# A change to a kernel

A Trainium2 kernel in raw Bass. Each change is traced through the code before it is run; then its result is given, and at the end why.

## The inputs

From the reference program:

~~~python
D_MODEL = 1024
BATCH = 1
SEQ = 1024
DEPTH = 1
D_SSM = 512
SSM_GROUP = 16
N_SSM_GROUPS = D_SSM // SSM_GROUP
SSM_STATE = 64
D_ATTN = D_MODEL - D_SSM
HEAD_DIM = 64
N_Q_HEADS = D_ATTN // HEAD_DIM
N_KV_HEADS = 2
Q_PER_KV = N_Q_HEADS // N_KV_HEADS
KV_DIM = N_KV_HEADS * HEAD_DIM
D_IN = D_SSM + D_ATTN + 2 * KV_DIM
WINDOW = 128
BLOCK = 128
N_BUCKETS = 32
MAX_DISTANCE = 128
D_FF = 2816
CONV_WIDTH = 3
N_MOD = 6
EPS = 1e-6
NEG_INF = -1e30
GRID_W = 64
CTX_LEN = 256
HG_DK = 128
HG_WIDTH = D_MODEL // 2
HG_HEADS = HG_WIDTH // HG_DK
HG_CHUNK = 64
SC_WIDTH = D_MODEL // 4
SC_TAPS = 3
SG_WIDTH = D_MODEL // 4
SG_HEADS = 4
SG_HEAD_DIM = SG_WIDTH // SG_HEADS
SG_CHUNK = 128
MIX_WIDTH = HG_WIDTH + SC_WIDTH + SG_WIDTH
HG_STATE_COLS = 3 * HG_WIDTH
IN_COLS = 5 * HG_WIDTH + 3 * SC_WIDTH + 2 * SG_WIDTH
ALPHA = (2 * DEPTH) ** 0.25
BETA = (8 * DEPTH) ** -0.25
TINY = 1e-30
O_Q = 3 * HG_WIDTH
O_G = 4 * HG_WIDTH
O_SC = 5 * HG_WIDTH
O_SG = O_SC + 3 * SC_WIDTH
def setup_inputs(seed=0):
    out = dict(first_inputs(seed))
    for name, value in second_inputs(seed + 1).items():
        if name != "x":
            out[name + "_2"] = value
    return out
def setup_inputs(seed=0):
    import zlib
    import numpy as np
    out = dict(_drawn_inputs(seed))
    spreads = {}
    factors = {'norm1_w': 3.841,
     'lam_re': 64.0,
     'lam_im': 29.76,
     'log_dt': 35.008,
     'ssm_b_re': 41.672,
     'ssm_b_im': 42.84,
     'ssm_c_re': 43.432,
     'ssm_c_im': 40.272,
     'b_glu': 8.0,
     'q_norm_w': 8.0,
     'k_norm_w': 8.0,
     'sinks': 173.711,
     'out_norm_ssm': 4.94,
     'out_norm_attn': 5.012,
     'norm2_w': 3.887,
     'conv_b': 8.0,
     'ctx_2': 85.911,
     'c_ctx_2': 5.48,
     'hg_norm_g_2': 2.819,
     'sg_ln_g_2': 2.716}
    for name, (base, spread) in spreads.items():
        noise = np.random.default_rng([zlib.crc32(name.encode()), seed]).standard_normal(out[name].shape)
        drawn = base * np.exp(spread * noise) if base else spread * noise
        out[name] = jnp.asarray(drawn.astype(out[name].dtype))
    for name, factor in factors.items():
        out[name] = (out[name] * factor).astype(out[name].dtype)
    return out
~~~

## The kernel

This version passes the check below. Parts that the changes do not touch are left out, as marked.

~~~python
import math
from contextlib import ExitStack
import numpy as np
import concourse.bass as bass
from concourse import mybir
F32 = mybir.dt.float32
BF16 = mybir.dt.bfloat16
I32 = mybir.dt.int32
U32 = mybir.dt.uint32
ALU = mybir.AluOpType
ACT = mybir.ActivationFunctionType
AX = mybir.AxisListType
P = 128
T = 1024
HALF = 512
D = 1024
KD = D // P
EPS = 1e-6
D_SSM, SSM_GROUP, N_GROUPS, SSM_STATE = 512, 16, 32, 64
U_TILES = D_SSM // P
S_TILES = N_GROUPS * SSM_STATE // P
SPU = S_TILES // U_TILES
HEAD_DIM, N_Q, N_KV = 64, 8, 2
# ... lines 24 to 27 left out
WINDOW = 128
# ... lines 29 to 32 left out
FT = D_FF // P
TAB = 32
GRID_W = 64
GRID_H = T // GRID_W
CTX = 256
TT = CTX + T
HG_DK, HG_HEADS, HG_WIDTH = 128, 4, 512
SC_WIDTH, SG_WIDTH, SG_HEADS, SG_HD = 256, 256, 4, 64
IN2 = 5 * HG_WIDTH + 3 * SC_WIDTH + 2 * SG_WIDTH
O_Q, O_G, O_SC = 3 * HG_WIDTH, 4 * HG_WIDTH, 5 * HG_WIDTH
# ... lines 43 to 47 left out
NCH = TT // CHUNK
CCH = CTX // CHUNK
# ... lines 50 to 55 left out
RB = 384
# ... lines 57 to 80 left out
class Kernel:
    def __init__(self, nc, ins, out, ctx):
        self.nc, self.ins, self.out, self.ctx = nc, ins, out, ctx
# ... lines 84 to 86 left out
        self.ident = self.sb("ident", [P, P])
        self.ones = self.sb("ones", [P, P])
        self.halves = self.sb("halves", [P, P])
        self.mod1 = self.sb("mod1", [P, 6, KD])
        self.mod2 = self.sb("mod2", [P, 6, KD, 2])
        self.gain = self.sb("gain", [P, 2, KD])
        self.cact = self.sb("cact", [P, 3, KD])
        self.xT = self.sb("xT", [P, KD, T])
# ... lines 95 to 104 left out
        self.ps = ctx.enter_context(nc.psum_tensor("ps", [P, 8, HALF], F32))
        self.mod_loaded = [self.sem(f"mod_loaded{i}") for i in range(2)]
        self.stage_ctx, self.stage_sems = ExitStack(), []
    def sb(self, name, shape, dt=F32):
        return self.ctx.enter_context(self.nc.sbuf_tensor(name, shape, dt))
    def sem(self, name):
        self.n_sems += 1
        s = self.stage_ctx.enter_context(self.nc.semaphore(f"{name}_{self.n_sems}"))
        self.stage_sems.append(s)
        return s
# ... lines 115 to 117 left out
            def _(sp):
                for s in self.stage_sems:
                    sp.sem_clear(s)
        self.stage_ctx.close()
        self.stage_ctx, self.stage_sems = ExitStack(), []
    def col(self, name, i=0, n=1):
        r = ROW_OF[name] + i
        return self.vec[:, r:r + n]
    def ar(self, at, *shape):
        n = int(np.prod(shape))
        assert at + n <= ARENA, (at, n)
        v = self.arena[:, at:at + n]
        names = "abcd"[:len(shape)]
        if len(shape) == 1:
            return v
        return v.rearrange(f"p ({' '.join(names)}) -> p {' '.join(names)}",
                           **{x: s for x, s in zip(names, shape)})
PASSES = ((0, 0), (0, 1), (1, 0))
def split_matmuls(pe, outs, lhs, rhs, n_k, start=True, stop=True, before=None):
    for kt in range(n_k):
# ... lines 138 to 144 left out
class WeightStream:
    def __init__(self, k, sources, used, raw_at, split_at, n_k=KD, width=P, whole=(), n_raw=2):
        self.sources, self.used, self.n_k, self.width, self.whole = sources, used, n_k, width, whole
        self.n_raw = n_raw
        self.exact = k.ar(split_at, 2, n_k, width)
        self.arrived = [16 * sum(len(x) for x in sources[n % n_raw:n + 1:n_raw]) for n in range(len(sources))]
        self.raw = k.ar(raw_at, n_raw, n_k, width)
        self.parts = k.ar(split_at, 2, n_k, width).rearrange("p a k n -> p (a k n)").bitcast(BF16)\
            .rearrange("p (r s k n) -> p r s k n", r=2, s=2, k=n_k)
        self.loaded = [k.sem(f"weights_in{i}") for i in range(n_raw)]
        self.hi_done, self.lo_done = map(k.sem, ("hi_done", "lo_done"))
# ... lines 156 to 168 left out
    def lo(self, dve, n):
        dve.wait_ge(self.hi_done, n + 1)
        if n in self.whole:
            if n >= 1:
                dve.wait_ge(self.lo_done, n)
            dve.sem_inc(self.lo_done, 1)
# ... lines 175 to 181 left out
def chained(eng, sem, start=0):
    count = [start]
    def link(instruction):
        count[0] += 1
        instruction.then_inc(sem, 1)
        eng.wait_ge(sem, count[0])
    return link
def stage_load(k):
    nc, ins = k.nc, k.ins
    raw = k.ar(0, N_VT, P)
    x_rows = k.ar(N_VT * P, T // P, D)
    rows_in, x_in, made, turned, copied = map(k.sem, ("rows_in", "x_in", "made", "turned", "copied"))
    def row_view(name, n):
        a = ins[name]
        flat = a.rearrange(" ".join("abcd"[:len(a.shape)]) + " -> (" + " ".join("abcd"[:len(a.shape)]) + ")")
        return flat
    loads = []
    for name, n in VECTORS:
        flat, at, done = row_view(name, n), ROW_OF[name], 0
        while done < n:
            m = min(n - done, P - (at + done) % P)
            tile, row = divmod(at + done, P)
            if name in ("q_norm_w", "k_norm_w"):
                for half in range(2):
                    loads.append((raw[row:row + 1, tile, half * HEAD_DIM:(half + 1) * HEAD_DIM],
                                  flat.rearrange("(a b) -> a b", a=1)))
            else:
                loads.append((raw[row:row + m, tile, :],
# ... lines 210 to 212 left out
    with nc.Block() as block:
        @block.sync
        def _(sp):
            for t in range(T // P):
# ... lines 217 to 224 stand in the diff
            pool.memset(k.ones[:, :], 1.0).then_inc(made, 1)
            pool.memset(k.eps[:, :], EPS).then_inc(made, 1)
            pool.memset(k.halves[:, :], 0.0).then_inc(made, 1)
            pool.wait_ge(made, 4)
            pool.affine_select(out=k.ident[:, :], in_=k.ident[:, :], compare_op=ALU.not_equal, fill=1.0,
# ... lines 230 to 234 left out
        def _(act):
            for dst, src in loads:
                act.dma_start(dst, src).then_inc(rows_in, 16)
        @block.tensor
        def _(pe):
            pe.wait_ge(made, 7)
            pe.wait_ge(rows_in, 16 * len(loads))
            for v in range(N_VT):
                n = min(P, N_ROWS - v * P)
                last = pe.transpose(k.ps[:, v // 4, (v % 4) * P:(v % 4) * P + n],
                                    raw[0:n, v, :], k.ident[0:n, 0:n])
            last.then_inc(turned, 1)
            pe.wait_ge(x_in, 16 * (T // P))
            unit = 0
            for f in range(KD):
                for g in groups:
                    if unit >= 6:
                        pe.wait_ge(copied, unit - 6 + 1 + 1)
                    bank = 2 + unit % 6
                    for n, t in enumerate(g):
                        last = pe.transpose(k.ps[:, bank, n * P:(n + 1) * P],
                                            x_rows[:, t, f * P:(f + 1) * P], k.ident[:, :])
                    last.then_inc(turned, 1)
                    unit += 1
        @block.vector
        def _(dve):
            dve.wait_ge(turned, 1)
            dve.tensor_copy(k.vec[:, 0:min(N_ROWS, 4 * P)], k.ps[:, 0, 0:min(N_ROWS, 4 * P)])
            dve.tensor_copy(k.vec[:, 4 * P:N_ROWS], k.ps[:, 1, 0:N_ROWS - 4 * P]).then_inc(copied, 1)
            for unit in range(2 * KD):
                f, g = divmod(unit, 2)
# ... lines 266 to 331 stand in the diff
        self.k, self.gain_index, self.src, self.dst, self.tiles, self.width = k, gain_index, src, dst, tiles, width
        self.shift, self.weight, self.scale, self.centre, self.split = shift, weight, scale, centre, split
        self.halves = [(a, min(a + HALF, tokens)) for a in range(0, tokens, HALF)]
        self.sq = k.ar(tmp_at, 4, HALF)
        self.rstd = k.ar(tmp_at + 2 * T, T)
        self.mean = k.ar(tmp_at + 3 * T, T)
        (self.sqd, self.used, self.normed, self.meaned, self.centred, self.v_ord, self.logged, self.rooted, self.hi_done,
         self.final, self.ready) = map(k.sem, ("sqd", "used", "normed", "meaned", "centred", "v_ord", "logged", "rooted",
                                               "hi_done", "final", "norm_ready"))
    def steps(self):
        return [(n, a, b, t) for n, (a, b) in enumerate(self.halves) for t in range(self.tiles)]
# ... lines 343 to 345 left out
    def pe(self, pe):
        k = self.k
        if self.centre:
            for n, a, b, t in self.steps():
                last = pe.matmul(self.sum_bank(2 + n), k.ones[:, :], self.src(t)[:, a:b], start=t == 0,
# ... lines 351 to 353 left out
        for i, (n, a, b, t) in enumerate(self.steps()):
# ... lines 355 to 357 left out
    def act_squares(self, act):
        for i, (n, a, b, t) in enumerate(self.steps()):
# ... lines 360 to 363 left out
            act.activation(self.sq[:, i % 4, 0:b - a], (self.dst if self.centre else self.src)(t)[:, a:b], ACT.Square)\
               .then_inc(self.sqd, 1)
    def act_root(self, act, n):
        a, b = self.halves[n]
        act.wait_ge(self.used, (n + 1) * self.tiles)
        act.activation(self.rstd[:, a:b], self.sum_bank(n), ACT.Ln, bias=self.k.eps[:, 0:1], scale=1.0 / self.width)\
# ... lines 370 to 418 left out
        def _(pe):
            norm.pe(pe)
        @block.scalar
        def _(act):
            norm.act_squares(act)
            norm.act_finish(act)
        @block.vector
        def _(dve):
            norm.dve_centre(dve)
            norm.dve_finish(dve)
# ... lines 429 to 439 left out
def stream_units(k, pe, stream, units, rhs, made, read, wait_parts=None):
# ... lines 441 to 463 left out
def stage_project(k):
    norm = norm1(k)
    nc, ins = k.nc, k.ins
# ... lines 467 to 469 left out
    made, read, v_made = map(k.sem, ("made", "read", "v_made"))
# ... lines 471 to 485 left out
        def _(sp):
            for n in range(units + 1):
                stream.load(sp, n)
# ... lines 489 to 502 left out
        def _(act):
            norm.act_squares(act)
            stream.hi(act, 0)
            stream.hi(act, 1)
            norm.act_finish(act)
            for n in range(2, units + 1):
                stream.hi(act, n)
# ... lines 510 to 524 left out
def stage_qk_norm(k):
# ... lines 526 to 529 left out
    sqd, summed, stat, root, v_ord = map(k.sem, ("sqd", "summed", "stat", "root", "v_ord"))
    with nc.Block() as block:
        @block.scalar
        def _(act):
            for n, (x, _) in enumerate(tiles):
                if n >= 2:
                    act.wait_ge(summed, n - 1)
                act.activation(sq[:, n % 2, :], x, ACT.Square).then_inc(sqd, 1)
                act.wait_ge(stat, n + 1)
                act.activation(rstd[:, n % 2, :], rstd[:, n % 2, :], ACT.Sqrt).then_inc(root, 1)
        @block.tensor
        def _(pe):
            for n in range(len(tiles)):
                pe.wait_ge(sqd, n + 1)
                if n >= 4:
                    pe.wait_ge(stat, n - 3)
                for half in range(2):
                    last = pe.matmul(k.ps[:, 2 * (n % 4) + half, :], k.halves[:, :],
                                     sq[:, n % 2, half * HALF:(half + 1) * HALF], start=True, stop=True)
                last.then_inc(summed, 1)
        @block.vector
        def _(dve):
            link = chained(dve, v_ord)
            for n, (x, w) in enumerate(tiles):
                r = rstd[:, n % 2, :]
                dve.wait_ge(summed, n + 1)
                dve.tensor_scalar(r, pair(k, n), 1.0 / HEAD_DIM, EPS, ALU.mult, ALU.add).then_inc(stat, 1)
                dve.wait_ge(root, n + 1)
                link(dve.reciprocal(r, r))
                link(dve.scalar_tensor_tensor(x, x, k.col(w), r, ALU.mult, ALU.mult))
A_Y = 0
A_BIAS = A_FREE
A_ATT = A_BIAS + N_Q * 2 * WINDOW
def stage_bias(k):
    nc, ins = k.nc, k.ins
    bias = k.ar(A_BIAS, N_Q, 2 * WINDOW)
    table, sel, rows = k.ar(A_ATT, N_Q), k.ar(A_ATT + 8, RB), k.ar(A_ATT + 8 + RB, RB)
# ... lines 567 to 570 left out
    loaded, ones_set, made, copied, stored, flip_set, fetched = map(
        k.sem, ("loaded", "ones_set", "made", "copied", "stored", "flip_set", "fetched"))
    with nc.Block() as block:
        @block.gpsimd
        def _(pool):
            pool.memset(flip, 0.0).then_inc(flip_set, 1)
            pool.wait_ge(flip_set, 1)
            pool.affine_select(out=flip, in_=flip, compare_op=ALU.not_equal, fill=1.0, base=1 - P,
                               pattern=[[1, P]], channel_multiplier=1).then_inc(flip_set, 1)
        @block.vector
        def _(dve):
            dve.memset(table[N_BUCKETS:N_BUCKETS + 1, :], 1.0).then_inc(ones_set, 1)
            dve.wait_ge(made, 1)
            dve.tensor_copy(rows[0:N_Q, :], k.ps[0:N_Q, 0, 0:RB]).then_inc(copied, 1)
            dve.wait_ge(made, 2)
            dve.tensor_copy(k.sink[:, :], k.ps[:, 1, 0:N_Q])
            dve.wait_ge(made, 3)
            dve.tensor_copy(bias.rearrange("p a b -> p (a b)"), k.ps[:, 2:6, :].rearrange("p b n -> p (b n)"))
# ... lines 589 to 602 left out
        def _(sp):
            sp.dma_start(table[0:N_BUCKETS, :], ins["rel_bias"]).then_inc(loaded, 16)
            sp.dma_start(sel[0:N_BUCKETS + 1, :], ins["bucket_sel"]).then_inc(loaded, 16)
            sp.dma_start(sink_row[0:1, :], ins["sinks"]).then_inc(loaded, 16)
            sp.wait_ge(copied, 1)
            sp.dma_start(rows_dram, rows[0:N_Q, :]).then_inc(stored, 16)
            sp.wait_ge(stored, 16)
            for h in range(N_Q):
                window = bass.AP(k.rows_dram, h * RB, [[1, P], [1, 2 * WINDOW]])
                sp.dma_start(mirrored[:, h, :], window).then_inc(fetched, 16)
def stage_attention(k):
    nc = k.nc
    q, kk, v = k.ar(A_Q, A_TILES, T), k.ar(A_K, N_KV, T), k.ar(A_V, NB, KV_DIM)
    bias = k.ar(A_BIAS, N_Q, 2 * WINDOW)
# ... lines 617 to 623 left out
    scored, softmaxed, turned, turned_read, mixed, mixed_read, maxed, exped, v_ord, sink_exp = map(
        k.sem, ("scored", "softmaxed", "turned", "turned_read", "mixed", "mixed_read", "maxed", "exped",
# ... lines 626 to 628 left out
    with nc.Block() as block:
        @block.tensor
        def _(pe):
            def scores(i):
# ... lines 633 to 636 left out
                for j in range(2):
                    h = 2 * t + j
                    rows = slice(64 * j, 64 * j + 64)
# ... lines 640 to 642 left out
            def mix(i):
# ... lines 644 to 652 left out
                last.then_inc(turned, 1)
# ... lines 654 to 670 left out
        def _(act):
            for i, (n, t) in enumerate(units):
                k0, nk = keys(n)
                act.wait_ge(maxed, i + 1)
                for j in range(2):
                    act.activation(probs[:, i % 2, j, 0:nk], logits[:, i % 2, j, 0:nk], ACT.Exp,
                                   bias=small[:, 1, j:j + 1], accum_out=small[:, 2, j:j + 1])
                    last = act.activation(small[:, 3, j:j + 1], k.sink[:, 2 * t + j:2 * t + j + 1], ACT.Exp,
                                          bias=small[:, 1, j:j + 1])
                last.then_inc(exped, 1)
                act.wait_ge(turned, i + 1)
                act.activation(probs_t[:, i % 2, :, :] if nk > P else probs_t[:, i % 2, 0:4:2, :],
                               k.ps[:, 4 + i % 2, :].rearrange("p (a b) -> p a b", b=P) if nk > P else
                               k.ps[:, 4 + i % 2, :].rearrange("p (a b) -> p a b", b=P)[:, 0:4:2, :],
                               ACT.Copy).then_inc(turned_read, 1)
# ... lines 686 to 715 left out
H_BT, H_CT = 0, 2 * S_TILES * P
# ... lines 717 to 721 left out
A_OUT = A_Z + 4 * T
A_S = A_OUT + 4 * T
# ... lines 724 to 748 left out
def stage_ssm_params(k):
    nc, ins = k.nc, k.ins
    h = views_hT(k)
    bt, ct = h(H_BT, 2, S_TILES, P), h(H_CT, 2, S_TILES, P)
# ... lines 753 to 759 left out
    loaded, made, spread, wide, turned, copied, v_ord, b_ord = map(
        k.sem, ("loaded", "made", "spread", "wide", "turned", "copied", "v_ord", "b_ord"))
    s = lambda i: small[:, i, :]
    (LR, DT, TH, N, R, X2, SN, CS, SIN, CM1, COS, MAG, AIM, AM1, DEN, FR, FI, T1, T2) = range(19)
    k.mag = s(MAG)
    k.powers = small[:, 19:19 + 10, :]
    k.tab, k.bt, k.ct = tab, bt, ct
    k.neg_powers = k.ssm_neg[:, :, :]
    lam_re, lam_im = k.col("lam_re", 0, S_TILES), k.col("lam_im", 0, S_TILES)
    with nc.Block() as block:
        @block.sync
        def _(sp):
            sp.dma_start(ldt[0:2, :], ins["log_dt"].rearrange("o (t k) -> (o k) t", k=2),
                         allow_slow_non_contiguous=True).then_inc(loaded, 16)
            for c, name in enumerate(("ssm_b_re", "ssm_b_im")):
                for half in range(2):
                    sp.dma_start(b_raw[64 * half:64 * half + 64, c],
                                 ins[name].rearrange("o (t k) p h -> (o k) p t h", k=2)[half]).then_inc(loaded, 16)
            for c, name in enumerate(("ssm_c_re", "ssm_c_im")):
                sp.dma_start(c_raw[:, c], ins[name].rearrange("o (j g) h p -> (o g h) j p", g=8)).then_inc(loaded, 16)
# ... lines 780 to 796 left out
        def _(pe):
# ... lines 798 to 801 left out
            for n in range(16):
                c, g = divmod(n % 8, 4)
                if n >= 7:
                    pe.wait_ge(copied, n - 6)
# ... lines 806 to 808 left out
                last.then_inc(turned, 1)
        @block.scalar
        def _(act):
            for n in range(16):
                c, g = divmod(n % 8, 4)
                act.wait_ge(turned, n + 1)
                act.activation((bt if n < 8 else ct)[:, c, 4 * g:4 * g + 4, :].rearrange("p a b -> p (a b)"),
                               k.ps[:, 1 + n % 7, :], ACT.Copy).then_inc(copied, 1)
        @block.vector
        def _(dve):
# ... lines 819 to 870 left out
            for c in range(2):
                for g in range(2):
                    rows = slice(64 * g, 64 * g + 64)
# ... lines 874 to 877 left out
            for c in range(2):
                for i in range(SPU):
                    for g in range(2):
                        m = row_mask[:, 2 * i + g:2 * i + g + 1]
                        link(ts(c_wide[:, c, i:S_TILES:SPU, 64 * g:64 * g + 64], c_raw[:, c],
                                m, 1.0 if c == 0 else -1.0, ALU.mult, ALU.mult))
            dve.sem_inc(wide, 1)
# ... lines 885 to 913 left out
def stage_ssm(k):
    nc = k.nc
    u = k.ar(A_U, U_TILES, T)
    tables, m_in, z, m_out, st = (k.ar(A_W, 3, 2, T), k.ar(A_IN, 4, T), k.ar(A_Z, 2, 2, T), k.ar(A_OUT, 4, T),
                                  k.ar(A_S, 2, 2, T))
    bu_made, in_done, in_added, scanned, out_done, out_added, y_made, y_sum, scaled, level, seeded, half_out = map(
        k.sem, ("bu_made", "in_done", "in_added", "scanned", "out_done", "out_added", "y_made",
                "y_sum", "scaled", "level", "seeded", "half_out"))
# ... lines 922 to 930 stand in the diff
                if i >= 1:
                    pe.wait_ge(in_done, 2 * i)
                for c in range(2):
                    for half in range(2):
                        last = pe.matmul(k.ps[:, 2 * c + half, :], k.bt[:, c, i, :],
                                         u[:, i // SPU, half * HALF:(half + 1) * HALF], start=True, stop=True)
                last.then_inc(bu_made, 1)
# ... lines 938 to 948 stand in the diff
                last.then_inc(y_made, 1)
            inputs(0)
            inputs(1)
            for i in range(N):
# ... lines 953 to 958 stand in the diff
                act.wait_ge(y_sum, j + 1)
                act.activation(u[:, j, :], u[:, j, :], ACT.Gelu_apprx_tanh)
            def table_level(i, l):
                w, n = tables[:, i % 3], POWERS[l]
                if l == 0:
                    if i >= 3:
                        act.wait_ge(out_done, i - 2)
                    act.activation(w[:, :, 0:TAB], k.tab[:, :, i, :], ACT.Copy).then_inc(seeded, 1)
# ... lines 967 to 969 left out
                act.activation(w[:, :, n:2 * n], w[:, :, 0:n], ACT.Copy,
                               scale=k.powers[:, 2 * l, i:i + 1]).then_inc(scaled, 1)
            for i in range(N):
                for l in range(L):
# ... lines 974 to 979 stand in the diff
            def table_level(i, l):
                if i >= N:
                    return
                w, n = tables[:, i % 3], POWERS[l]
# ... lines 984 to 988 left out
            def rotate_in(i):
                if i >= N:
# ... lines 991 to 1011 left out
                dve.tensor_tensor(m_out[:, 1, :], zz[:, 1, :], w[:, 1, :], ALU.mult).then_inc(half_out, 1)
                table_level(i + 2, 3)
                dve.tensor_tensor(m_out[:, 2, :], zz[:, 1, :], w[:, 0, :], ALU.mult)
                dve.tensor_tensor(m_out[:, 3, :], zz[:, 0, :], w[:, 1, :], ALU.mult).then_inc(out_done, 1)
# ... lines 1016 to 1022 stand in the diff
                    table_level(i, l)
                if i == 0:
                    rotate_in(0)
            for i in range(N):
                scan(i, 0)
                table_level(i + 2, 0)
                scan(i, 1)
                table_level(i + 2, 1)
                rotate_in(i + 1)
# ... lines 1032 to 1040 stand in the diff
                if i >= 2:
                    pool.wait_ge(out_done, i - 1)
                pool.wait_ge(in_done, 2 * i + 1)
                pool.tensor_tensor(z[:, i % 2, 0, :], m_in[:, 0, :], m_in[:, 1, :], ALU.add).then_inc(in_added, 1)
                pool.wait_ge(in_done, 2 * i + 2)
                pool.tensor_tensor(z[:, i % 2, 1, :], m_in[:, 2, :], m_in[:, 3, :], ALU.subtract).then_inc(in_added, 1)
            add_in(0)
            for i in range(N):
                if i + 1 < N:
# ... lines 1050 to 1057 left out
def split_tiles(k, act, dve, n, src, part, hi_done, lo_done):
    for t in range(n):
        if act is not None:
            act.activation(part(0, t), src(t), ACT.Copy).then_inc(hi_done, 1)
        else:
            dve.wait_ge(hi_done, t + 1)
            dve.tensor_tensor(part(1, t), src(t), part(0, t), ALU.subtract).then_inc(lo_done, 1)
def stage_glu(k):
    nc, ins = k.nc, k.ins
# ... lines 1067 to 1069 left out
    made, gated, z_hi, z_lo = map(k.sem, ("made", "gated", "z_hi", "z_lo"))
    src = ins["w_glu"].rearrange("o (k p) n -> p (o k) n", p=P)
    stream = WeightStream(k, [[src[:, :, n * P:(n + 1) * P]] for n in range(U_TILES)], made,
                          A_WG + 2 * U_TILES * D_SSM + U_TILES * T, A_WG, n_k=U_TILES)
    with nc.Block() as block:
        @block.sync
        def _(sp):
            for n in range(U_TILES):
                stream.load(sp, n)
        @block.tensor
        def _(pe):
            pe.wait_ge(z_lo, U_TILES)
            stream_units(k, pe, stream, U_TILES, lambda s, kt, half: zs(s, kt)[:, half * HALF:(half + 1) * HALF],
                         made, None)
        @block.scalar
        def _(act):
            split_tiles(k, act, None, U_TILES, lambda t: z[:, t, :], zs, z_hi, z_lo)
            for n in range(U_TILES):
                stream.hi(act, n)
                if n >= 1:
                    act.wait_ge(made, n)
                    act.activation(gate[:, n - 1, :], pair(k, n - 1), ACT.Sigmoid, bias=k.col("b_glu", n - 1)).then_inc(gated, 1)
            act.wait_ge(made, U_TILES)
            act.activation(gate[:, U_TILES - 1, :], pair(k, U_TILES - 1), ACT.Sigmoid,
                           bias=k.col("b_glu", U_TILES - 1)).then_inc(gated, 1)
        @block.vector
        def _(dve):
            split_tiles(k, None, dve, U_TILES, lambda t: z[:, t, :], zs, z_hi, z_lo)
            for n in range(U_TILES):
                stream.lo(dve, n)
            for n in range(U_TILES):
                dve.wait_ge(gated, n + 1)
                dve.tensor_tensor(z[:, n, :], z[:, n, :], gate[:, n, :], ALU.mult)
# ... lines 1103 to 1109 left out
def stage_out_projection(k, name, gate, residual_scale=None, src_at=None):
    nc, ins = k.nc, k.ins
    parts = lambda s, t: k.hT[:, s, t, 0:T]
    src = ins[name].rearrange("o (k p) n -> p (o k) n", p=P)
    made, read, v_ord, mix_hi, mix_lo = map(k.sem, ("made", "read", "v_ord", "mix_hi", "mix_lo"))
# ... lines 1115 to 1117 left out
        def _(sp):
            for n in range(KD):
                stream.load(sp, n)
        @block.tensor
        def _(pe):
            if src_at is not None:
                pe.wait_ge(mix_lo, KD)
            stream_units(k, pe, stream, KD, lambda s, kt, half: parts(s, kt)[:, half * HALF:(half + 1) * HALF], made, read)
        @block.scalar
        def _(act):
            if src_at is not None:
                split_tiles(k, act, None, KD, lambda t: k.ar(src_at, KD, T)[:, t, :], parts, mix_hi, mix_lo)
            for n in range(KD):
                stream.hi(act, n)
# ... lines 1132 to 1150 left out
def ffn_up(k, w_name, n_taps, convolve, finish, norm):
    nc, ins = k.nc, k.ins
# ... lines 1153 to 1156 left out
    src = ins[w_name].rearrange("o (k p) (s j n) -> j s p (o k) n", p=P, s=2, n=P)
    loaded, hi, lo, made, centre, conved, acted, g_hi, done = (
        [k.sem(f"{name}{b}") for b in range(2)] for name in
        ("loaded", "hi", "lo", "made", "centre", "conved", "acted", "g_hi", "done"))
    v_ord = k.sem("v_ord")
# ... lines 1162 to 1164 left out
    with nc.Block() as block:
        @block.sync
        def _(sp):
            with sp.Fori(0, FT // 2) as i:
                for b in range(2):
                    sp.wait_ge(lo[1 - b], i + 1)
                    for s in range(2):
                        sp.dma_start(raw[:, s], src[2 * i + b, s]).then_inc(loaded[b], 16)
        @block.tensor
        def _(pe):
            pe.sem_inc(made[0], 1)
            pe.sem_inc(made[1], 1)
# ... lines 1177 to 1193 left out
        def _(act):
            def split_hi(i, b):
                act.wait_ge(loaded[b], i * 32 + 32)
                act.wait_ge(made[b], i + 1)
                act.activation(w[:, b, :, 0], raw, ACT.Copy).then_inc(hi[b], 1)
            def unit(i, b):
# ... lines 1200 to 1206 left out
                act.activation(g[:, 0, 2 * i + b, :], c[0], ACT.Copy).then_inc(g_hi[b], 1)
# ... lines 1208 to 1219 left out
        def _(dve):
# ... lines 1221 to 1232 left out
            dve.sem_inc(done[0], 1)
            dve.sem_inc(done[1], 1)
            dve.sem_inc(lo[1], 1)
# ... lines 1236 to 1246 left out
def ffn_down(k, w_name, gate, residual_scale):
    nc, ins = k.nc, k.ins
# ... lines 1249 to 1252 left out
    src = ins[w_name].rearrange("o (k p) (m n) -> m p (o k) n", p=P, n=P)
    loaded, hi, lo, made, done, scaled = (
        [k.sem(f"{name}{b}") for b in range(2)] for name in ("loaded", "hi", "lo", "made", "done", "scaled"))
    with nc.Block() as block:
        @block.sync
        def _(sp):
            with sp.Fori(0, KD // 2) as i:
                for b in range(2):
                    sp.wait_ge(lo[1 - b], i + 1)
                    sp.dma_start(raw, src[2 * i + b]).then_inc(loaded[b], 16)
        @block.tensor
        def _(pe):
            pe.sem_inc(made[0], 1)
            pe.sem_inc(made[1], 1)
# ... lines 1267 to 1275 left out
        def _(act):
            with act.Fori(0, KD // 2) as i:
                for b in range(2):
                    act.wait_ge(loaded[b], i * 16 + 16)
                    act.wait_ge(made[b], i + 1)
                    act.activation(w[:, b, 0], raw, ACT.Copy).then_inc(hi[b], 1)
        @block.vector
        def _(dve):
# ... lines 1284 to 1293 left out
            dve.sem_inc(done[0], 1)
            dve.sem_inc(done[1], 1)
            dve.sem_inc(lo[1], 1)
# ... lines 1297 to 1305 left out
def conv_causal(k, engine, eng, j, c, p, sems):
    w = k.col("conv_w", 0, 6 * FT).rearrange("p (t s j) -> p t s j", t=3, s=2)
    bias = k.col("conv_b", 0, 2 * FT).rearrange("p (s j) -> p s j", s=2)
# ... lines 1309 to 1325 left out
    eng.sem_inc(conved, 1)
def finish_silu(k, engine, eng, c, p, g, sem):
    if engine == "scalar":
        eng.activation(c[1], c[1], ACT.Silu).then_inc(sem, 1)
    else:
        eng.tensor_tensor(g, c[0], c[1], ALU.mult).then_inc(sem, 1)
def conv_grid(k, engine, eng, j, c, p, sems):
    w = k.col("ffn_conv_w_2", 0, 9 * FT).rearrange("p (t j) -> p t j", t=9)
    if engine == "scalar":
        eng.activation(c[0], p[0], ACT.Identity, bias=k.col("ffn_conv_b_2", 0, FT)[:, bass.ds(j, 1)],
                       scale=w[:, 4, bass.ds(j, 1)]).then_inc(sems, 1)
# ... lines 1337 to 1339 left out
    src = p[0].rearrange("p (r c) -> p r c", c=GRID_W)
    n = 0
    for di in (-1, 0, 1):
        for dj in (-1, 0, 1):
# ... lines 1344 to 1348 left out
            eng.scalar_tensor_tensor(to, src[:, r0 + di:r1 + di, c0 + dj:c1 + dj],
                                     w[:, 3 * (di + 1) + dj + 1, bass.ds(j, 1)], to, ALU.mult, ALU.add).then_inc(v_ord, 1)
            n += 1
            eng.wait_ge(v_ord, base + n)
    eng.sem_inc(conved, 1)
def finish_gelu(k, engine, eng, c, p, g, sem):
    if engine == "scalar":
        eng.activation(c[0], c[0], ACT.Gelu).then_inc(sem, 1)
    else:
        eng.tensor_tensor(g, c[0], p[1], ALU.mult).then_inc(sem, 1)
# ... lines 1359 to 1370 left out
def stage_context(k):
    nc, ins = k.nc, k.ins
    rows = k.ar(0, CCH, D)
    loaded, turned, ones_set, masked, v_ord, exped, subtracted = map(
        k.sem, ("loaded", "turned", "ones_set", "masked", "v_ord", "exped", "subtracted"))
# ... lines 1376 to 1380 left out
        def _(sp):
            sp.dma_start(rows, ins["ctx_2"].rearrange("o (t p) d -> p (o t) d", p=P)).then_inc(loaded, 16)
        @block.tensor
        def _(pe):
            pe.wait_ge(loaded, 16)
            for f in range(KD):
                for t in range(CCH):
                    last = pe.transpose(k.ps[:, f // 2, (f % 2) * CTX + t * P:(f % 2) * CTX + (t + 1) * P],
                                        rows[:, t, f * P:(f + 1) * P], k.ident[:, :])
            last.then_inc(turned, 1)
        @block.scalar
        def _(act):
            act.wait_ge(subtracted, 1)
            act.activation(p_exp, p_exp, ACT.Exp).then_inc(exped, 1)
# ... lines 1395 to 1432 left out
def stage_short_conv(k):
    nc, ins = k.nc, k.ins
# ... lines 1435 to 1437 left out
    made, copied, used, x_ready, centre, v_ord = map(
        k.sem, ("made", "copied", "used", "x_ready", "centre", "v_ord"))
    parts = [(part, t) for t in range(n_t) for part in (1, 2, 0)]
    src = ins["w_in_2"].rearrange("o (k p) n -> p (o k) n", p=P)
    columns = [O_SC + part * SC_WIDTH + t * P for part, t in parts]
# ... lines 1443 to 1445 left out
        def _(sp):
            for n in range(len(parts)):
                stream.load(sp, n)
# ... lines 1449 to 1492 left out
def stage_spatial_gate(k):
    nc, ins = k.nc, k.ins
# ... lines 1495 to 1505 left out
    rows = k.ar(at, 2 * SG_WIDTH + SG_HEADS * P); at += 2 * SG_WIDTH + SG_HEADS * P
    stats = k.ar(at, 2, nb * SG_HEADS); at += 2 * nb * SG_HEADS
    mix = k.ar(B_MIX, KD, T)
    loaded, made, v_made, prep, copied, normed, mixed, v_ord, rooted, to_root = map(
        k.sem, ("loaded", "made", "v_made", "prep", "copied", "normed", "mixed", "v_ord", "rooted", "to_root"))
# ... lines 1511 to 1514 left out
        def _(sp):
            sp.dma_start(w, ins["w_in_2"].rearrange("o (k p) n -> p (o k) n", p=P)[:, :, O_SG:IN2]).then_inc(w_loaded, 16)
            sp.dma_start(ws, ins["sg_w_2"].rearrange("o g t s -> t (o g) s")).then_inc(loaded, 16)
            sp.dma_start(rows[0:1, 0:SG_WIDTH], ins["sg_ln_g_2"]).then_inc(loaded, 16)
            sp.dma_start(rows[0:1, SG_WIDTH:2 * SG_WIDTH], ins["sg_ln_b_2"]).then_inc(loaded, 16)
            sp.dma_start(rows[0:1, 2 * SG_WIDTH:], ins["sg_b_2"].rearrange("o g t -> o (g t)")).then_inc(loaded, 16)
# ... lines 1521 to 1596 left out
def stage_hgrn(k):
    nc, ins = k.nc, k.ins
# ... lines 1599 to 1646 left out
        s, _ = slot(job)
        return k.ps[:, 2 * s:2 * s + 2, :].rearrange("p b n -> p (b n)")
    made = [k.sem(f"made{i}") for i in range(3)]
# ... lines 1650 to 1672 left out
    with nc.Block() as block:
        @block.sync
        def _(sp):
            for n in range(5 * HG_HEADS):
                stream.load(sp, n)
        @block.tensor
        def _(pe):
            def front(n, piece, steps=(0, 1)):
# ... lines 1681 to 1686 left out
                if piece in (V0, V1):
                    chunks = range(8) if piece == V0 else range(8, NCH)
# ... lines 1689 to 1693 left out
                else:
                    first, end = {Z0: (0, T), Z1: (T, TT)}.get(piece, (CTX, TT))
# ... lines 1696 to 1771 left out
        def _(act):
# ... lines 1773 to 1776 left out
            def signal(job, done):
                s, use = slot(job)
                act.wait_ge(read[s], use + 1)
                act.sem_inc(done, 1)
            def front(n, piece):
# ... lines 1782 to 1785 left out
                if piece in (V0, V1):
                    chunks = slice(0, 8) if piece == V0 else slice(8, NCH)
# ... lines 1788 to 1796 left out
            def softplus_parts(n):
# ... lines 1798 to 1805 left out
                act.activation(l1, l1, ACT.Ln, bias=1.0).then_inc(l_ready, 1)
# ... lines 1807 to 1838 left out
            def inverse_root(n):
                job = (n, "ss", 0)
                wait_made(act, job)
                act.activation(root, banks(job), ACT.Ln, bias=k.eps[:, 0:1], scale=1.0 / HG_DK).then_inc(read[slot(job)[0]], 1)
# ... lines 1843 to 1890 left out
        def _(dve):
# ... lines 1892 to 1978 left out
            def chain_states(n):
# ... lines 1980 to 1996 left out
                dve.sem_inc(states_ready, 1)
                for i in range(2):
                    dve.sem_inc(read[slot((n, "kv", i))[0]], 1)
            def finish(h):
                dve.wait_ge(root_ready, h + 1)
                link(dve.tensor_tensor(root, o_ps, root, ALU.mult))
                dve.sem_inc(o_free, 1)
# ... lines 2004 to 2015 left out
            for n, (h, d) in enumerate(units):
# ... lines 2017 to 2044 left out
                dve.sem_inc(selected, 1)
                decayed_keys(n + 1)
            finish(HG_HEADS - 1)
def stage_starts(k):
    set_ = k.sem("starts_set")
    with k.nc.Block() as block:
        @block.gpsimd
        def _(pool):
            pool.memset(k.chunk_starts[:, :], 1.0).then_inc(set_, 1)
            pool.wait_ge(set_, 1)
            pool.memset(k.chunk_starts[:, 0:TT + 1:CHUNK], 0.0).then_inc(set_, 1)
# ... lines 2056 to 2064 left out
def stage_up2(k):
    norm = Norm(k, 0, lambda t: k.xT[:, t, :], lambda t: k.ar(4 * T, KD, T)[:, t, :], KD, D,
               shift=lambda t: k.mod2[:, 3, t, 0:1], weight=lambda t: k.gain[:, 0, t:t + 1],
               scale=(k.mod2[:, 4, :, 0], None), centre=True, tmp_at=0, split=lambda t, s: k.hT[:, s, t, 0:T])
    ffn_up(k, "ffn_up_2", 8, conv_grid, finish_gelu, norm)
def stage_down2(k):
    ffn_down(k, "ffn_down_2", lambda j: k.mod2[:, 5, bass.ds(j, 1), 0], ALPHA)
def stage_ln2(k):
    stage_ln(k, "ln2_g_2", "ln2_b_2")
def stage_store(k):
    nc = k.nc
    rows = k.ar(0, T // P, D)
    turned, copied, stored = map(k.sem, ("turned", "copied", "stored"))
    with nc.Block() as block:
        @block.tensor
        def _(pe):
            for n in range(2 * (T // P)):
                t, g = divmod(n, 2)
                if n >= 8:
                    pe.wait_ge(copied, n - 7)
                for i in range(4):
                    f = 4 * g + i
                    last = pe.transpose(k.ps[:, n % 8, i * P:(i + 1) * P], k.xT[:, f, t * P:(t + 1) * P], k.ident[:, :])
                last.then_inc(turned, 1)
        @block.vector
        def _(dve):
            for n in range(2 * (T // P)):
                t, g = divmod(n, 2)
                dve.wait_ge(turned, n + 1)
                dve.tensor_copy(rows[:, t, g * HALF:(g + 1) * HALF], k.ps[:, n % 8, :]).then_inc(copied, 1)
        @block.sync
        def _(sp):
            for t in range(T // P):
                sp.wait_ge(copied, 2 * t + 2)
                sp.dma_start(k.out[0, t * P:(t + 1) * P, :], rows[:, t, :]).then_inc(stored, 16)
            sp.wait_ge(stored, 16 * (T // P))
# ... lines 2101 to 2103 left out
    stage_mixer_norms, stage_out1, stage_up1, stage_down1,
    stage_starts, stage_context, stage_modulate2, stage_short_conv, stage_spatial_gate, stage_hgrn,
    stage_out2, stage_ln1, stage_up2, stage_down2, stage_ln2, stage_store,
]
MAX_STAGE_SEMS = 90
# ... lines 2109 to 2114 stand in the diff
                k.release_sems()
        k.stage_ctx.close()
def lay_out(inputs):
    arrays = {name: np.ascontiguousarray(a) for name, a in inputs.items()}
    arrays["bucket_sel"] = bucket_selection()
    return arrays
def kernel(**inputs):
# ... lines 2122 to 2125 left out
    ins = {name: nc.dram_tensor(f"{name}_dram", a.shape, mybir.dt.from_np(a.dtype), kind="ExternalInput").ap()
           for name, a in arrays.items()}
    out = nc.dram_tensor("out_dram", (1, T, D), F32, kind="ExternalOutput").ap()
    build_program(nc, ins, out)
    r = run_bass_kernel_spmd(nc, [{f"{name}_dram": a for name, a in arrays.items()}], core_ids=[0])
    return r.results[0]["out_dram"]
~~~

## The check

Each version is built for the chip and then run in the instruction-level simulator with its race detector on. The run must end, and the outputs must be finite and agree with the reference within bounds. A version can fail by a data race, a semaphore race, a deadlock, NaN or inf, wrong values, a read of memory that it has not written, or a refusal by the build. The simulator fills memory that was never written with NaN and refuses most reads of bytes that still belong to an earlier tile.

## Change 1, to the kernel above

~~~diff
--- before.py
+++ after.py
@@ -217,8 +217,8 @@
                 sp.dma_start(x_rows[:, t, :], ins["x"][0, t * P:(t + 1) * P, :]).then_inc(x_in, 16)
             sp.wait_ge(x_in, 16 * (T // P))
             sp.wait_ge(rows_in, 16 * len(loads))
-            for w, src, loaded in modulation_weights(k):
-                sp.dma_start(w, src[0]).then_inc(loaded, 16)
+            for m, (w, src) in enumerate(modulation_weights(k)):
+                sp.dma_start(w, src).then_inc(k.mod_loaded[m], 16)
         @block.gpsimd
         def _(pool):
             pool.memset(k.ident[:, :], 0.0).then_inc(made, 1)
@@ -266,66 +266,102 @@
                 dve.wait_ge(turned, unit + 2)
                 dve.tensor_copy(k.xT[:, f, g * HALF:(g + 1) * HALF],
                                 k.ps[:, 2 + unit % 6, :]).then_inc(copied, 1)
-M_ROWS = 0
 M_W = N_VT * P + T // P * D
-M_ROWS2 = M_W + 2 * KD * D
+M_ROW = M_W + 2 * KD * D
 def modulation_weights(k):
-    return [(k.ar(M_W + i * KD * D, KD, D), k.ins[name].rearrange("o (k p) (m n) -> m p (o k) n", p=P, m=6), k.mod_loaded[i])
-            for i, name in enumerate(("w_mod", "ada_w_2"))]
+    src = k.ins["w_mod"].rearrange("o (k p) (m n) -> m p (o k) n", p=P, m=6)
+    return [(k.ar(M_W + m * KD * D, KD, D), src[m]) for m in range(2)]
 def stage_modulation(k):
     nc = k.nc
-    loads = modulation_weights(k)
-    rows = [k.ar(M_ROWS, 6 * D)[0:1, :], k.ar(M_ROWS2, 6 * D)[0:2, :]]
-    vectors = [lambda kt: k.cact[:, 0, kt:kt + 1], lambda kt: k.cact[:, 1:3, kt]]
-    bias = [k.col(name, 0, 48) for name in ("b_mod", "ada_b_2")]
-    silu_c, turned = map(k.sem, ("silu_c", "turned"))
-    made = [k.sem(f"made{i}") for i in range(2)]
-    copied = [k.sem(f"copied{i}") for i in range(2)]
-    def out_banks(i):
-        return k.ps[0:1 + i, 2 * i:2 * i + 2, :]
+    weights = [w for w, _ in modulation_weights(k)]
+    row = k.ar(M_ROW, 2 * D)[0:1, :]
+    silu_c, made, copied, turned = map(k.sem, ("silu_c", "made", "copied", "turned"))
     with nc.Block() as block:
-        @block.sync
-        def _(sp):
-            with sp.Fori(0, 5) as m:
-                for i, (w, src, loaded) in enumerate(loads):
-                    sp.wait_ge(made[i], m + 1)
-                    sp.dma_start(w, src[m + 1]).then_inc(loaded, 16)
         @block.tensor
         def _(pe):
             pe.wait_ge(silu_c, 1)
-            with pe.Fori(0, 6) as m:
-                for i, (w, _, loaded) in enumerate(loads):
-                    pe.wait_ge(copied[i], m + 1)
-                    pe.wait_ge(loaded, m * 16 + 16)
-                    for kt in range(KD):
-                        for half in range(2):
-                            last = pe.matmul(out_banks(i)[:, half, :], vectors[i](kt), w[:, kt, half * HALF:(half + 1) * HALF],
-                                             start=kt == 0, stop=kt == KD - 1)
-                    last.then_inc(made[i], 1)
-            for i in range(2):
-                pe.wait_ge(copied[i], 7)
-                for f in range(48):
-                    last = pe.transpose(k.ps[:, 4 + i, (1 + i) * f:(1 + i) * (f + 1)], rows[i][:, f * P:(f + 1) * P],
-                                        k.ident[0:1 + i, 0:1 + i])
+            for m in range(2):
+                pe.wait_ge(k.mod_loaded[m], 16)
+                for kt in range(KD):
+                    for half in range(2):
+                        last = pe.matmul(k.ps[0:1, 2 * m + half, :], k.cact[:, 0, kt:kt + 1],
+                                         weights[m][:, kt, half * HALF:(half + 1) * HALF], start=kt == 0, stop=kt == KD - 1)
+                last.then_inc(made, 1)
+            for m in range(2):
+                pe.wait_ge(copied, m + 1)
+                for f in range(m * KD, (m + 1) * KD):
+                    last = pe.transpose(k.ps[:, 4, f:f + 1], row[:, f * P:(f + 1) * P], k.ident[0:1, 0:1])
             last.then_inc(turned, 1)
         @block.scalar
         def _(act):
             act.activation(k.cact[:, :, :], k.vec[:, 0:3 * KD].rearrange("p (c f) -> p c f", c=3),
                            ACT.Silu).then_inc(silu_c, 1)
-            act.sem_inc(copied[0], 1)
-            act.sem_inc(copied[1], 1)
-            with act.Fori(0, 6) as m:
-                for i in range(2):
-                    act.wait_ge(made[i], m + 1)
-                    act.activation(rows[i][:, bass.ds(m * D, D)], out_banks(i).rearrange("p b n -> p (b n)"), ACT.Copy)\
-                       .then_inc(copied[i], 1)
+            for m in range(2):
+                act.wait_ge(made, m + 1)
+                act.activation(row[:, m * D:(m + 1) * D], k.ps[0:1, 2 * m:2 * m + 2, :].rearrange("p b n -> p (b n)"),
+                               ACT.Copy).then_inc(copied, 1)
         @block.vector
         def _(dve):
             dve.wait_ge(turned, 1)
-            dve.tensor_tensor(k.mod1[:, :, :].rearrange("p m f -> p (m f)"), k.ps[:, 4, 0:48], bias[0], ALU.add)
-            for c in range(2):
-                dve.tensor_tensor(k.mod2[:, :, :, c].rearrange("p m f -> p (m f)"),
-                                  k.ps[:, 5, 0:96].rearrange("p (f c) -> p f c", c=2)[:, :, c], bias[1], ALU.add)
+            dve.tensor_tensor(k.mod1[:, 0:2, :].rearrange("p m f -> p (m f)"), k.ps[:, 4, 0:2 * KD],
+                              k.col("b_mod", 0, 2 * KD), ALU.add)
+class LateModulation:
+    def __init__(self, k, row_at):
+        self.k = k
+        w1, w2 = (k.ins[name].rearrange("o (k p) n -> p (o k) n", p=P) for name in ("w_mod", "ada_w_2"))
+        self.chunks = [(w1[:, :, c:c + HALF], 1, c // P) for c in range(2 * D, 6 * D, HALF)] + \
+                      [(w2[:, :, c:c + HALF], 2, c // P) for c in range(0, 6 * D, HALF)]
+        self.w = [k.xT[:, 4 * i:4 * i + 4, :].rearrange("p a b -> p (a b)").rearrange("p (k n) -> p k n", k=KD)
+                  for i in range(2)]
+        self.row = k.ar(row_at, HALF)
+        self.rows, self.columns = k.ps[:, 6, :], k.ps[:, 7, :]
+        self.kept, self.back, self.made, self.copied, self.turned = map(k.sem, ("kept", "back", "made", "copied", "turned"))
+        self.loaded = [k.sem(f"loaded{i}") for i in range(2)]
+    def sync(self, sp):
+        k = self.k
+        sp.dma_start(k.x_kept, k.xT[:, :, :]).then_inc(self.kept, 16)
+        sp.wait_ge(self.kept, 16)
+        for c, (src, _, _) in enumerate(self.chunks):
+            if c >= 2:
+                sp.wait_ge(self.made, c - 1)
+            sp.dma_start(self.w[c % 2], src).then_inc(self.loaded[c % 2], 16)
+        sp.wait_ge(self.made, len(self.chunks))
+        sp.dma_start(k.xT[:, :, :], k.x_kept).then_inc(self.back, 16)
+        sp.wait_ge(self.back, 16)
+    def turn(self, pe, c):
+        _, m, f0 = self.chunks[c]
+        first = f0 if m == 1 else 6 * KD + 2 * f0
+        pe.wait_ge(self.copied, c + 1)
+        for f in range(HALF // P):
+            last = pe.transpose(self.columns[:, first + m * f:first + m * (f + 1)], self.row[0:m, f * P:(f + 1) * P],
+                                self.k.ident[0:m, 0:m])
+        last.then_inc(self.turned, 1)
+    def pe(self, pe, c):
+        _, m, _ = self.chunks[c]
+        vectors = (lambda kt: self.k.cact[:, 0, kt:kt + 1]) if m == 1 else (lambda kt: self.k.cact[:, 1:3, kt])
+        pe.wait_ge(self.loaded[c % 2], 16 * (c // 2 + 1))
+        if c >= 1:
+            pe.wait_ge(self.copied, c)
+        for kt in range(KD):
+            last = pe.matmul(self.rows[0:m, :], vectors(kt), self.w[c % 2][:, kt, :], start=kt == 0, stop=kt == KD - 1)
+        last.then_inc(self.made, 1)
+        if c >= 1:
+            self.turn(pe, c - 1)
+    def act(self, act, c):
+        m = self.chunks[c][1]
+        act.wait_ge(self.made, c + 1)
+        if c >= 1:
+            act.wait_ge(self.turned, c)
+        act.activation(self.row[0:m, :], self.rows[0:m, :], ACT.Copy).then_inc(self.copied, 1)
+    def dve(self, dve):
+        k = self.k
+        dve.wait_ge(self.turned, len(self.chunks))
+        dve.tensor_tensor(k.mod1[:, 2:6, :].rearrange("p m f -> p (m f)"), self.columns[:, 2 * KD:6 * KD],
+                          k.col("b_mod", 2 * KD, 4 * KD), ALU.add)
+        for c in range(2):
+            dve.tensor_tensor(k.mod2[:, :, :, c].rearrange("p m f -> p (m f)"),
+                              self.columns[:, 6 * KD:18 * KD].rearrange("p (f c) -> p f c", c=2)[:, :, c],
+                              k.col("ada_b_2", 0, 6 * KD), ALU.add)
 class Norm:
     def __init__(self, k, gain_index, src, dst, tiles, width, shift, weight, scale, centre=False, tokens=T, tmp_at=0,
                  split=None):
@@ -922,9 +958,15 @@
     N = S_TILES
     L = len(POWERS)
     bu = [k.ps[:, 2 * c:2 * c + 2, :].rearrange("p b n -> p (b n)") for c in range(2)]
-    def y_banks(j):
-        return 4 + 2 * (j % 2)
+    y_ps = k.ps[:, 4:6, :]
+    late = LateModulation(k, A_S + 4 * T)
+    def late_chunks(i):
+        n = len(late.chunks)
+        return range(i * n // N, (i + 1) * n // N)
     with nc.Block() as block:
+        @block.sync
+        def _(sp):
+            late.sync(sp)
         @block.tensor
         def _(pe):
             def inputs(i):
@@ -938,11 +980,11 @@
             def outputs(i):
                 j = i // SPU
                 pe.wait_ge(out_added, 2 * i + 2)
-                if i % SPU == 0 and j >= 2:
-                    pe.wait_ge(y_sum, j - 1)
+                if i % SPU == 0 and j >= 1:
+                    pe.wait_ge(y_sum, j)
                 for c in range(2):
                     for half in range(2):
-                        last = pe.matmul(k.ps[:, y_banks(j) + half, :], k.ct[:, c, i, :],
+                        last = pe.matmul(y_ps[:, half, :], k.ct[:, c, i, :],
                                          st[:, i % 2, c, half * HALF:(half + 1) * HALF],
                                          start=i % SPU == 0 and c == 0, stop=i % SPU == SPU - 1 and c == 1,
                                          skip_group_check=True)
@@ -953,6 +995,9 @@
                 if i + 2 < N:
                     inputs(i + 2)
                 outputs(i)
+                for c in late_chunks(i):
+                    late.pe(pe, c)
+            late.turn(pe, len(late.chunks) - 1)
         @block.scalar
         def _(act):
             def gelu(j):
@@ -974,6 +1019,12 @@
                     table_level(i, l)
                 if i >= 2 * SPU - 1 and i % SPU == SPU - 1:
                     gelu(i // SPU - 1)
+                if i >= 3:
+                    for c in late_chunks(i - 3):
+                        late.act(act, c)
+            for i in range(N - 3, N):
+                for c in late_chunks(i):
+                    late.act(act, c)
             gelu(U_TILES - 1)
         @block.vector
         def _(dve):
@@ -1016,7 +1067,7 @@
             def skip(j):
                 dve.wait_ge(y_made, SPU * (j + 1))
                 dve.scalar_tensor_tensor(u[:, j, :], u[:, j, :], k.col("ssm_d", j),
-                                         k.ps[:, y_banks(j):y_banks(j) + 2, :].rearrange("p b n -> p (b n)"),
+                                         y_ps.rearrange("p b n -> p (b n)"),
                                          ALU.mult, ALU.add).then_inc(y_sum, 1)
             for i in range(2):
                 for l in range(L):
@@ -1032,9 +1083,10 @@
                 table_level(i + 2, 2)
                 rotate_out(i)
                 table_level(i + 2, 4)
-                if i >= SPU and i % SPU == 1:
+                if i >= SPU and i % SPU == 0:
                     skip(i // SPU - 1)
             skip(U_TILES - 1)
+            late.dve(dve)
         @block.gpsimd
         def _(pool):
             def add_in(i):
@@ -2109,6 +2161,7 @@
 def build_program(nc, ins, out):
     with ExitStack() as ctx:
         k = Kernel(nc, ins, out, ctx)
+        k.x_kept = nc.dram_tensor("x_kept", (P, KD, T), F32, kind="Internal").ap()
         for stage in STAGES:
             stage(k)
             if len(k.stage_sems) > MAX_STAGE_SEMS:
~~~

### Trace

1. Hunks in order.
- stage_load: SP loads `w_mod` blocks 0 and 1 into the two M_W slots, signalling `k.mod_loaded[m]`.
- Constants and stage_modulation: only 2 of 6 blocks of `mod1`; PSUM banks 0-3 for rows, bank 4 for columns; row at `M_ROW`, 2*D wide.
- New `LateModulation`: 20 chunks of 512 columns, weights in `k.xT`, row in the arena, banks 6 and 7, seven semaphores.
- stage_ssm: y goes from banks 4-7 to 4-5; SP block added; late work on PE, ACT and DVE; `skip` moved from `i % SPU == 1` to `== 0`.
- build_program: DRAM tensor `x_kept`.

2. Early modulation. `src[m]` is [128, 8, 1024], equal to the slot shape. Each semaphore gets one +16 and PE waits 16. The wait on `silu_c` precedes every read of `cact`. For m=0 PE writes banks 0-1, for m=1 banks 2-3, so ACT's copy of banks 0-1 never meets PE's writes. PE waits `copied >= 1` before f=0..7 and `>= 2` before f=8..15, matching row columns 0:1024 and 1024:2048. DVE reads bank 4 columns 0:16 after `turned`, placed on the last transpose; the Trainium skill's tensor engine page says matmuls complete in program order. `mod1[:, 0:2]` has 16 values against `b_mod` 0:16. The removed Fori takes `made[i]`, `copied[i]` and the priming increments away together. The row sits where the old 6*D row started, so it fits.

3. Who reads the missing `mod1[2:6]` and `mod2` before stage_ssm? Printed `mod2` uses are in up2, down2 and the second half, after stage_ssm. The body of `norm1` is left out; blocks 0 and 1 are the shift and scale a first norm would need. Norm's gain computation is left out too.

4. `xT` as a weight buffer. `sp.dma_start(k.x_kept, k.xT[:, :, :])` is followed by `sp.wait_ge(self.kept, 16)` before any load. Each slot is 4*1024 = 4096 values = 8*512. Chunk 0 goes to slot 0, chunk 1 to slot 1, chunk 2 waits `made >= 1` (chunk 0 consumed), chunk 19 waits `made >= 18`, which is chunk 17's end, same slot. Restore waits `made >= 20`, then `back` is waited. Two in-flight DMAs on one `loaded`? Load c+2 follows made c+1, and that matmul waited for load c's full count, so no sharing. Waits: c=0:16, c=2:32, c=18:160; all right. DMA ordering is by completion semaphore, as the Trainium skill's DMA page asks. No printed line of stage_ssm reads `xT`.

5. Chunks and columns. w1: c=1024..3584 step 512, eight chunks, f0=16..44, targets 16:48. w2: twelve chunks, f0=0..44, `first = 48 + 2*f0`, targets 48:144. All inside bank 7's 512 columns. DVE reads 16:48 and 48:144 with c innermost, as the transposes of a [2,128] row give. `b_mod` 16:48 has 32 values for `mod1[:, 2:6]`; `ada_b_2` has 48. Each DVE op has only one PSUM tensor. Output [128, m] fp32 from row[0:m] and ident[0:m,0:m] is legal.

6. Chunk handshake. pe(0): loaded 16, eight matmuls into bank 6, made=1. act(0): made 1, copy, copied=1. pe(1): copied >= 1, matmuls, made=2, then turn(0), turned=1. act(1): made 2, turned >= 1, so the row is free and PE has left bank 6. The closing `late.turn(pe, 19)` waits copied 20, turned reaches 20, and DVE waits 20. At the change of m (c=8) act(8) waits turned 8, so turn(7) has read the row. Bank 6 never has PE and ACT together; bank 7 has DVE only after turned 20.

7. Can the shared accumulation be disturbed? y uses banks 4 and 5, each with `start` at i%4==0, c==0. Late starts clear bits only in banks 6 and 7, and bu starts in 0-3. The PSUM page confines `first_mm` to the output's bank. No harm.

8. Single y buffer. outputs(4) waits `y_sum >= 1`, outputs(8) 2, outputs(12) 3. skip(0) runs in DVE trip 4, skip(1) in 8, skip(2) in 12, skip(3) after the loop. skip(0) waits `y_made >= 4`, so outputs(3). PE reaches outputs(3) after inputs(5), which waits `in_done >= 10`, rotate_in(4), in DVE trip 3. It also needs late.pe of trips 0-2. Would the old place, trip 5, matter? It is no longer used. `skip(0)` writes u[:,0] in place; inputs(0..3) were issued before outputs(3) on PE, so those reads are done.

9. Cycle between PE, ACT and DVE? ACT handles chunks of trip i at its trip i+3, after table levels. late_chunks: 0:{0}, 1:{1}, 2:{2}, 3:{3,4}, ..., 15:{18,19}. Hardest place: pe(4) in PE trip 3 needs act(3), in ACT trip 6. ACT trip 6 needs `out_done >= 4`, rotate_out(3), and DVE's levels for table 6, made in DVE trip 4 through `table_level(i + 2, 3)` inside rotate_out(4). DVE trip 4 needs rotate_in(5), fed by inputs(5), issued at the start of PE trip 3, before the late work. Pool's state for tile 3 needs only older outputs. So act(3) is reached, then pe(4), then act(4). skip(0) comes after the trip-4 table levels, needs outputs(3), already issued. No cycle.

10. Middle trip: PE trip 7, chunks 8 and 9. pe(9) needs ACT trip 10, thus DVE trip 8 up to rotate_out(8), which needs inputs(9), issued first in PE trip 7; skip(1) follows those levels. ACT gelu at 7 waits y_sum 1, at 11 waits 2, at 15 waits 3, all from DVE trips 4, 8, 12. End: ACT trip 15, then chunks of trips 13, 14, 15; PE trip 15 needs copied 18 and 19, supplied there; act(19) waits turned 19, given by pe(19). gelu(3) follows, waiting for skip(3), which needs only outputs(15), before the last chunks. The inner waits of the table levels and Pool's output addition are left out; the printed interface matches this.

11. Row placement. `st` is 2*2*T = 4T, so `A_S + 4 * T` starts right after it and 512 words follow. ARENA and any layout beyond are left out; `k.ar` asserts the bound. From the previous code ARENA is at least N_VT*128 + 8192 + 16384 + 6144, and N_VT is at least 5 (N_ROWS exceeds 512), so 31360 words. The ssm buffers from u to st are 26T = 26624; with another 4T kept elsewhere 30720, plus 512 gives 31232. Plausibly fits. Whether `small` lives there is in left-out lines 753-759 and stays open.

12. Semaphores: stage_ssm gains 7, stage_modulation loses 2 (six to four), against a release threshold of 90 and 256 in hardware. Little pressure.

13. Weighing: no fault in printed lines. The riskiest new access is overwriting `xT` with weights, closed by `sp.wait_ge(self.kept, 16)` before and `sp.wait_ge(self.made, len(self.chunks))` ahead of the restore. Residual risk is the arena spot past `st` and the unseen table-level waits. The forecast is that the version will pass.

Verdict before the run: it passes the check (chance of passing: 83 in 100).

### Result

The version passed the check.

## Why change 1 passed

A near version deadlocked:

~~~text
DeadlockException: Deadlock detected!
simulate(): machine quiescent with 46 timeline(s) still parked — deadlock:
  core 0 I-3133: parked on SemWait { wait: SyncWait { sync_type: semaphore, id: 173, ant_name: Some("made_74"), wait_mode: sem_ge_imm, wait_value: Some(5), wait_reg: None }, receive_overhead_ns: 0 }
  core 0 I-3270: parked on SemWait { wait: SyncWait { sync_type: semaphore, id: 174, ant_name: Some("copied_75"), wait_mode: sem_ge_imm, wait_value: Some(4), wait_reg: None }, receive_overhead_ns: 29 }
[cut]
~~~

From that version to this one:

~~~diff
--- before.py
+++ after.py
@@ -1020,8 +1020,8 @@
                 if i >= 2 * SPU - 1 and i % SPU == SPU - 1:
                     gelu(i // SPU - 1)
-                if i >= 4:
-                    for c in late_chunks(i - 4):
+                if i >= 3:
+                    for c in late_chunks(i - 3):
                         late.act(act, c)
-            for i in range(N - 4, N):
+            for i in range(N - 3, N):
                 for c in late_chunks(i):
                     late.act(act, c)
~~~

The easiest break is a cycle through a PE trip that holds two chunks. `late_chunks(3)` is chunks 3 and 4. Within that trip `late.pe(pe, 4)` waits `copied` >= 4, which only `late.act(act, 3)` gives.

With `if i >= 3` and `late_chunks(i - 3)`, chunk 3 is copied in ACT trip 6, after table 6. DVE makes its part of table 6 in trip 4, where `rotate_in(i + 1)` needs only inputs(5). PE issued those before `outputs(3)` and the late chunks, so the copy is reached.

The near version copied chunk 3 in ACT trip 7, after table 7. DVE's later levels of table 7 stand after `rotate_in(6)`, which needs inputs(6) from PE trip 4. PE is still in trip 3, parked on `copied` >= 4, so the circle closes. The waits by which ACT needs DVE's levels and `rotate_in(6)` needs inputs(6) are in left-out lines, so those two links are inferred.

The message shows this: I-3270 waits for `copied_75` to reach 4, likely PE in chunk 4. I-3133 waits for `made_74` to reach 5, likely SP before loading chunk 6. The message names no engine, and the list is cut. The deciding rule comes from the code: each engine's stream waits in order, so the copy may lag no further than the inputs PE has already issued.

The trace in hindsight. The forecast was right. Step 9 decided it: it picked chunk 4 in PE trip 3, found act(3) in ACT trip 6, and saw that inputs(5) is issued before the late work. Step 10 repeated this for chunks 8 and 9.

Step 5 is false in "c=1024..3584 step 512": `range(2 * D, 6 * D, HALF)` gives 2048..5632. Its eight chunks, f0=16..44 and targets 16:48 are right.

Steps 3, 10 and 11 left doubts on unprinted lines: `norm1` and the gains, the table-level and Pool waits, and the arena past `st`, where "another 4T" was a guess. The pass settles them for the simulator run. A chip run was not run.

To carry over. When side work is threaded through engine loops with a fixed lag, take a trip that holds two items and follow the second item's wait through every engine, checking that the release does not need work the waiting engine issues only in its next trip.
